# A change to a kernel

A Trainium2 kernel in raw Bass. Each change is traced through the code before it is run; then its result is given, and at the end why.

## The inputs

From the reference program:

~~~python
D_MODEL = 2048
BATCH = 1
SEQ = 128
DEPTH = 2
DEC_BATCH = 1
DEC_SEQ = 256
PAST_LEN = 128
GRID_W = 64
HEAD_DIM = 128
N_Q_HEADS = 12
N_KV_HEADS = 4
Q_PER_KV = N_Q_HEADS // N_KV_HEADS
ATTN_WIDTH = N_Q_HEADS * HEAD_DIM
KV_WIDTH = N_KV_HEADS * HEAD_DIM
WINDOW = 128
BLOCK = 128
ROPE_THETA = 10000.0
FOURIER_GROUPS = 4
FOURIER_WIDTH = D_MODEL // 4
FOURIER_GROUP_DIM = FOURIER_WIDTH // FOURIER_GROUPS
POOL_WINDOWS = (2, 4, 8, 16)
POOL_WIDTH = D_MODEL // 2
POOL_GROUP_DIM = POOL_WIDTH // len(POOL_WINDOWS)
SGU_HEADS = 4
SGU_WIDTH = D_MODEL // 2
SGU_GROUP_DIM = SGU_WIDTH // SGU_HEADS
SGU_CHUNK = 128
MIX_WIDTH = ATTN_WIDTH + FOURIER_WIDTH
IN_WIDTH = 2 * ATTN_WIDTH + 2 * KV_WIDTH + 2 * FOURIER_WIDTH
EVEN_SPLITS = (ATTN_WIDTH, ATTN_WIDTH + KV_WIDTH, ATTN_WIDTH + 2 * KV_WIDTH,
               2 * ATTN_WIDTH + 2 * KV_WIDTH, 2 * ATTN_WIDTH + 2 * KV_WIDTH + FOURIER_WIDTH)
N_ATTN_LAYERS = (DEPTH + 1) // 2
N_POOL_LAYERS = DEPTH // 2
EPS = 1e-6
def setup_inputs(seed: int = 0) -> dict:
    key = jax.random.key(seed)
    ks = jax.random.split(key, 18)
    f32 = jnp.float32
    nrm = lambda k, shp: jax.random.normal(k, shp, f32)
    d_inv = D_MODEL ** -0.5
    return {
        "x_prompt": nrm(ks[0], (BATCH, SEQ, D_MODEL)),
        "x_sample": nrm(ks[1], (DEC_BATCH, DEC_SEQ, D_MODEL)),
        "cache_k": nrm(ks[2], (DEC_BATCH, N_ATTN_LAYERS, PAST_LEN, N_KV_HEADS, HEAD_DIM)),
        "cache_v": nrm(ks[3], (DEC_BATCH, N_ATTN_LAYERS, PAST_LEN, N_KV_HEADS, HEAD_DIM)),
        "c": nrm(ks[4], (DEC_BATCH, D_MODEL)),
        "c_ctx": nrm(ks[5], (D_MODEL,)),
        "w_ada": nrm(ks[6], (DEPTH, D_MODEL, 3 * D_MODEL)) * (0.5 * d_inv),
        "b_ada": nrm(ks[7], (DEPTH, 3 * D_MODEL)) * 0.02,
        "norm_pre": 1.0 + 0.02 * nrm(ks[8], (DEPTH, D_MODEL)),
        "norm_post": 1.0 + 0.02 * nrm(ks[9], (DEPTH, D_MODEL)),
        "w_in": nrm(ks[10], (DEPTH, D_MODEL, IN_WIDTH)) * d_inv,
        "w_out": nrm(ks[11], (DEPTH, MIX_WIDTH, D_MODEL)) * (MIX_WIDTH ** -0.5),
        "attn_sink": 0.5 * nrm(ks[12], (N_ATTN_LAYERS, N_Q_HEADS)),
        "pool_w": nrm(ks[13], (N_POOL_LAYERS, len(POOL_WINDOWS), POOL_GROUP_DIM, POOL_GROUP_DIM)) * (POOL_GROUP_DIM ** -0.5),
        "pool_scale": 1.0 + 0.02 * nrm(ks[14], (N_POOL_LAYERS, POOL_WIDTH)),
        "sgu_norm": 1.0 + 0.02 * nrm(ks[15], (N_POOL_LAYERS, SGU_WIDTH)),
        "sgu_w": nrm(ks[16], (N_POOL_LAYERS, SGU_HEADS, SGU_CHUNK, SGU_CHUNK)) * (SGU_CHUNK ** -0.5),
        "sgu_b": 1.0 + 0.02 * nrm(ks[17], (N_POOL_LAYERS, SGU_HEADS, SGU_CHUNK)),
    }
def setup_inputs(seed=0):
    import zlib
    import numpy as np
    out = dict(_drawn_inputs(seed))
    spreads = {}
    factors = {'norm_pre': 2.951,
     'norm_post': 6.972,
     'attn_sink': 64.0,
     'pool_scale': 64.0,
     'sgu_norm': 58.352,
     'sgu_b': 61.271,
     'cache_k': 8.0,
     'cache_v': 8.0}
    for name, (base, spread) in spreads.items():
        noise = np.random.default_rng([zlib.crc32(name.encode()), seed]).standard_normal(out[name].shape)
        drawn = base * np.exp(spread * noise) if base else spread * noise
        out[name] = __import__('jax').numpy.asarray(drawn.astype(out[name].dtype))
    for name, factor in factors.items():
        out[name] = (out[name] * factor).astype(out[name].dtype)
    return out
~~~

## The kernel

This version passes the check below. Parts that the changes do not touch are left out, as marked.

~~~python
from contextlib import ExitStack
import concourse.bass as bass
from concourse import mybir
F32 = mybir.dt.float32
F32R = mybir.dt.float32r
ALU = mybir.AluOpType
ACT = mybir.ActivationFunctionType
AX = mybir.AxisListType
P = 128
D = 2048
TOKS = 3
NT = TOKS * P
KT = D // P
CW = 512
# ... lines 15 to 17 left out
EPS = 1e-6
SCALE = HD ** -0.5
# ... lines 20 to 26 stand in the diff
]
N_IN = len(IN_CHUNKS[0])
N_OUT = D // CW
PER_LAYER = N_IN + N_OUT
CHUNKS = [(layer, kind, col) for layer in range(2)
          for kind, col in IN_CHUNKS[layer] + [("out", CW * j) for j in range(N_OUT)]]
NTH = [sum(x[:2] == CHUNKS[c][:2] for x in CHUNKS[:c]) for c in range(len(CHUNKS))]
ROPED = {"k": 0, "q": 1}
# ... lines 35 to 48 stand in the diff
    at = {}
    def put(c, s, *entry):
        c, s = c + s // KT, s % KT
# ... lines 52 to 70 stand in the diff
            if c in (L1 - 1, 2 * L1 - 1):
                continue
            for n in range(2):
# ... lines 74 to 79 stand in the diff
                put(nxt, step * t + 2, "turn", c, t)
            if kind == "vd":
                put(nxt, step * t + 1, "evac2", c, t)
                put(nxt, step * t + 5, "mix", c, t)
    first = 3 * KT + 4
# ... lines 85 to 94 left out
        for layer in range(2):
            put(layer * L1 + N_IN, k + 1, "o", layer, 8 + k)
    for g in range(4):
        put(9, 3 + 3 * g, "dft_ctx", g)
        put(9, 4 + 3 * g, "dft_lat", g)
        put(9, 5 + 3 * g, "dft_ch", g)
        c, s = L1 + 1 + g // 2, 4 + 4 * (g % 2)
# ... lines 102 to 128 stand in the diff
    table = timetable()
# ... lines 130 to 144 stand in the diff
            size = 4
            for n in shape:
                size *= n
            if at is None:
                at = place[0]
                place[0] += (size + 31) // 32 * 32
            return nc.alloc_sbuf_tensor_at(name, [P, *shape], dt, offset=at)
        x = tensor("x", [TOKS, D])
        mixed = tensor("mixed", [TOKS, D])
        h_op = tensor("h_op", [2, KT, NT], F32R)
        region = place[0]
        qk_t = tensor("qk_t", [16, NT])
# ... lines 157 to 162 stand in the diff
        ident = tensor("ident", [P])
# ... lines 164 to 171 stand in the diff
        weight_rows = tensor("weight_rows", [CW])
        silu = tensor("silu", [2, CW])
# ... lines 174 to 181 left out
        stat = tensor("stat", [8, TOKS])
# ... lines 183 to 188 left out
        v_nat = in_area("v_nat", [TOKS, CW], 0)
# ... lines 190 to 216 left out
        bank = [ctx.enter_context(nc.psum_tensor(f"bank{i}", [P, CW], F32)) for i in range(8)]
        def acc(c, t):
            return bank[3 * (c % 2) + t]
# ... lines 220 to 229 stand in the diff
        pool_in = sem("pool_in")
        pool_w_in = [sem("pool_w_in0"), sem("pool_w_in1")]
        sgu_in = sem("sgu_in")
        stored = sem("stored")
        k_stored = sem("k_stored")
        v_stored = sem("v_stored")
# ... lines 236 to 248 stand in the diff
        neg_max_ready = sem("neg_max_ready")
        sink_shifted = sem("sink_shifted")
# ... lines 251 to 255 left out
        y_root = sem("y_root")
        x_ready = sem("x_ready")
# ... lines 258 to 264 stand in the diff
        act_own = sem("act_own")
        dve_own = sem("dve_own")
        def side_bank(e):
            return bank[6 + nth_side[e] % 2]
        def wait_full(eng, *e):
            eng.wait_ge(side_full[nth_side[e] % 2], nth_side[e] // 2 + 1)
        def wait_free(eng, *e):
            eng.wait_ge(side_free[nth_side[e] % 2], nth_side[e] // 2 + 1)
        def filled(ins, e):
            ins.then_inc(side_full[nth_side[e] % 2], 1)
        def freed(ins, e):
            ins.then_inc(side_free[nth_side[e] % 2], 1)
        def wait_acc(eng, c, t):
            if CHUNKS[c][1] in ROPED:
                eng.wait_ge(roped_ready, nth_roped[c, t] + 1)
            else:
# ... lines 281 to 290 stand in the diff
        gate_chunks = [(c, t) for c in range(len(CHUNKS)) if CHUNKS[c][1] in GATED for t in range(TOKS)]
        nth_gate = {ct: n for n, ct in enumerate(gate_chunks)}
# ... lines 293 to 297 left out
        v_chunk = next(c for c in range(len(CHUNKS)) if CHUNKS[c][1] == "v")
# ... lines 299 to 301 left out
        def gate_of(layer, k):
            kinds = (("ga", "gb"), ("gc", "gd"))[layer]
            col = k * P
            for c, (at_layer, kind, _) in enumerate(CHUNKS):
                if at_layer == layer and kind in kinds and GATED[kind] + CW * NTH[c] == col // CW * CW:
                    return c
# ... lines 308 to 316 stand in the diff
                        sp.wait_ge(ada_done, early.index(old) + 1)
                    else:
                        wait_full(sp, *ada_entry[old[1:]])
                slot = raw[:, n % RAW, :]
                if what[0] == "ada":
                    layer, third = BLOCKS[what[1]]
# ... lines 323 to 329 stand in the diff
                                 w[:, 4 * quarter:4 * quarter + 4, col:col + CW])\
                        .then_inc(raw_in[n % RAW], 16)
            for t in range(TOKS):
                sp.wait_ge(x_ready, TOKS + t + 1)
                dst = y_prompt[0] if t == 0 else y_sample[0, (t - 1) * P:t * P, :]
                sp.dma_start(dst, x[:, t, :]).then_inc(stored, 16)
            sp.wait_ge(stored, 16 * TOKS)
            sp.wait_ge(k_stored, 16)
            sp.wait_ge(v_stored, 16)
        @block.gpsimd
# ... lines 340 to 348 stand in the diff
                if n:
                    pool.wait_ge(rows_done, n)
                pool.dma_start(weight_rows[:, :], norm_rows[n]).then_inc(weight_in, 16)
            def load_pool_w(g):
                if g >= 2:
                    wait_full(pool, "pool_mix", g - 2, 1)
                pool.dma_start(pool_w_sb[:, g % 2, :, :],
# ... lines 356 to 383 stand in the diff
            pool.dma_start(sgu_w_sb[:, :, :], sgu_wt).then_inc(pool_in, 16)
# ... lines 385 to 391 left out
        def _(pe):
            def ada_products(dst, m, k, start, stop):
                n = nth_load[("ada", m, k)]
                wait_load(pe, "ada", m, k)
                for j in range(4):
                    last = pe.matmul(dst[32 * j:32 * j + 32, :], cond[:, k, :],
                                     raw[:, n % RAW, CW * j:CW * (j + 1)],
                                     start=start, stop=stop)
                return last
            def operand(layer, kind, part, k, t):
                src = o_low if kind == "out" and k < 8 else h_op
                return src[:, part, k, t * P:(t + 1) * P]
            def k_step(c, k):
# ... lines 405 to 414 stand in the diff
                hi = w_hi[:, half % WRING, k % 2, :]
# ... lines 416 to 421 left out
                if k % 2:
                    last.then_inc(mm_done, 1)
            def side_product(e):
                n = nth_side[e]
                out = side_bank(e)
# ... lines 427 to 452 stand in the diff
                    layer, k = e[1:]
# ... lines 454 to 456 left out
                elif what == "gate_y":
                    c, n_cond = e[1:]
                    layer, _, col = CHUNKS[c]
                    j = col // CW
                    pe.wait_ge(rows_done, NORM_BLOCKS.index(GATE_BLOCK[layer]) + 1)
# ... lines 462 to 468 left out
                elif what == "scores":
# ... lines 470 to 472 left out
                    wait_free(pe, "turn", first_q + g, t)
                    for s in range(1 if t == 0 else TOKS):
                        wait_free(pe, "turn", roped_chunks[0], s)
# ... lines 476 to 542 left out
                elif what == "mix":
                    c, t = e[1:]
                    pe.wait_ge(vn_ready, TOKS * NTH[c] + t + 1)
                    for i in range(2):
# ... lines 547 to 557 stand in the diff
                for e in table.get(p, ()):
# ... lines 559 to 561 left out
        def _(act):
            own = [0]
            def then_own(ins):
                own[0] += 1
                ins.then_inc(act_own, 1)
                act.wait_ge(act_own, own[0])
            def round_half(half):
                wait_load(act, "mm", half // 2)
                if half >= WRING:
                    act.wait_ge(mm_done, half - WRING + 1)
                n = nth_load["mm", half // 2]
                src = raw[:, n % RAW, (half % 2) * 2 * CW:(half % 2 + 1) * 2 * CW]
                act.activation(w_hi[:, half % WRING, :, :].rearrange("p k n -> p (k n)"), src, ACT.Copy)\
                    .then_inc(hi_ready, 1)
            def norm_x(layer):
                for t in range(TOKS):
                    if layer == 0:
                        if t == 0:
                            act.wait_ge(x_in, 16 * TOKS)
                    else:
                        act.wait_ge(x_ready, t + 1)
                    act.activation(mixed[:, t, :], x[:, t, :], ACT.Square, accum_out=stat[:, 4, t:t + 1])\
# ... lines 584 to 589 stand in the diff
            def square_y(c):
# ... lines 591 to 600 left out
            def part(e):
# ... lines 602 to 620 stand in the diff
                    wait_full(act, *e)
                    dst = (o_low if k < 8 else h_op)[:, 0, k, :]
                    act.activation(dst, side_bank(e)[:, 0:NT], ACT.Copy).then_inc(op_hi, 1)
# ... lines 624 to 677 left out
                elif what == "mix":
                    c, t = e[1:]
                    wait_full(act, *e)
                    for i in range(2):
                        h = 2 * NTH[c] + i
                        last = act.activation(mixed[:, t, 1024 + h * GROUP:1024 + (h + 1) * GROUP],
                                              side_bank(e)[:, i * GROUP:(i + 1) * GROUP], ACT.Identity,
                                              bias=sgu_b_sb[:, h:h + 1], scale=1.0)
# ... lines 686 to 693 left out
            act.dma_start(cond_in[:, :, :], cond_cols).then_inc(cond_landed, 16)
            for t in range(TOKS):
                src = x_prompt[0] if t == 0 else x_sample[0, (t - 1) * P:t * P, :]
                act.dma_start(x[:, t, :], src).then_inc(x_in, 16)
            act.wait_ge(cond_landed, 16)
# ... lines 699 to 711 stand in the diff
            def then_own(ins):
                own[0] += 1
                ins.then_inc(dve_own, 1)
                dve.wait_ge(dve_own, own[0])
            def split_half(half):
                dve.wait_ge(hi_ready, half + 1)
                n = nth_load["mm", half // 2]
                src = raw[:, n % RAW, (half % 2) * 2 * CW:(half % 2 + 1) * 2 * CW]
                hi = w_hi[:, half % WRING, :, :].rearrange("p k n -> p (k n)").bitcast(F32)
# ... lines 721 to 737 stand in the diff
                dve.wait_ge(y_squared, TOKS * N_OUT * (layer + 1))
                then_own(dve.tensor_reduce(stat[:, 0, :], sq[:, :, :], AX.X, ALU.add))
                dve.tensor_scalar(stat[:, 1, :], stat[:, 0, :], 1.0 / D, EPS, ALU.mult, ALU.add).then_inc(y_mean, 1)
                dve.wait_ge(y_root, layer + 1)
                then_own(dve.reciprocal(stat[:, 3, :], stat[:, 2, :]))
                wait_free(dve, "gate_y", layer * L1 + L1 - 1, 1)
                for t in range(TOKS):
                    dve.scalar_tensor_tensor(out=x[:, t, :], in0=mixed[:, t, :], scalar=stat[:, 3, t:t + 1],
                                             in1=x[:, t, :], op0=ALU.mult, op1=ALU.add).then_inc(x_ready, 1)
            def rotate(c, t):
                n = nth_roped[c, t]
                src = acc(c, t)
                if n:
                    prev = next(ct for ct, i in nth_roped.items() if i == n - 1)
                    wait_full(dve, "turn", *prev)
                if n == 1:
                    dve.wait_ge(k_stored, 16)
                    wait_free(dve, "h", 0, KT - 1)
                if t == 0:
                    dve.tensor_copy(roped[:, :], src[:, :]).then_inc(roped_ready, 1)
# ... lines 758 to 769 left out
                then_own(dve.tensor_tensor(roped[:, :].rearrange("p (h d) -> p h d", h=4),
                                           src[:, :].rearrange("p (h d) -> p h d", h=4), cos, ALU.mult))
# ... lines 772 to 785 stand in the diff
                        freed(dve.tensor_tensor(dst[:, :], side_bank(e)[:, :], dst[:, :], ALU.add), e)
                    if k + n == KT:
                        wait_free(dve, *e)
# ... lines 789 to 805 stand in the diff
                elif what == "o":
                    layer, k = e[1:]
                    dst = o_low if k < 8 else h_op
# ... lines 809 to 811 left out
                elif what == "scores":
# ... lines 813 to 824 left out
                    dve.tensor_scalar(neg_max[:, u:u + 1], row_max[:, u:u + 1], -SCALE, neg_sinks[:, u:u + 1],
                                      ALU.mult, ALU.min).then_inc(neg_max_ready, 1)
# ... lines 827 to 831 left out
                elif what == "denominator":
# ... lines 833 to 835 left out
                    dve.tensor_tensor(inv_sum[:, s], sinks[:, s], neg_max[:, s], ALU.add).then_inc(sink_shifted, 1)
# ... lines 837 to 926 left out
                elif what == "gate_y":
                    c, n_cond = e[1:]
                    col = CHUNKS[c][2]
# ... lines 930 to 935 left out
                elif what == "residual":
# ... lines 937 to 956 stand in the diff
    row_select = np.zeros((P, 2, P), np.float32)
    for j in range(4):
        for cond in range(2):
# ... lines 960 to 975 left out
    both = np.concatenate([c256, s256], axis=1).reshape(2, P, 4 * P).transpose(1, 0, 2).reshape(P, 8 * P)
    dft = np.concatenate([c128, s128, both, c128, -s128], axis=1)
    def pool(length, window):
        at = np.arange(length)
        lo, hi = np.clip(at - window // 2, 0, length), np.clip(at + window // 2, 0, length)
        src = np.arange(length)[:, None]
# ... lines 982 to 990 left out
def kernel(x_prompt, x_sample, cache_k, cache_v, c, c_ctx, w_ada, b_ada, norm_pre, norm_post, w_in, w_out,
# ... lines 992 to 995 left out
    def spread(row):
        out = np.zeros((P, CW), np.float32)
        for j in range(4):
            for cond in range(2):
                out[32 * j + cond] = row[CW * j:CW * (j + 1)]
        return out
    a = {name: np.asarray(v) for name, v in dict(
# ... lines 1003 to 1015 stand in the diff
        "cache_v": a["cache_v"][0, 0].reshape(P, CW),
# ... lines 1017 to 1035 left out
~~~

## The check

Each version is built for the chip and then run in the instruction-level simulator with its race detector on. The run must end, and the outputs must be finite and agree with the reference within bounds. A version can fail by a data race, a semaphore race, a deadlock, NaN or inf, wrong values, a read of memory that it has not written, or a refusal by the build. The simulator fills memory that was never written with NaN and refuses most reads of bytes that still belong to an earlier tile.

## Change 1, to the kernel above

~~~diff
--- before.py
+++ after.py
@@ -20,7 +20,7 @@
 WINDOWS = (2, 4, 8, 16)
 GROUP = 256
 IN_CHUNKS = [
-    [("k", 1536), ("v", 2048), ("q", 0), ("q", 512), ("q", 1024),
+    [("v", 2048), ("k", 1536), ("q", 0), ("q", 512), ("q", 1024),
      ("ga", 2560), ("ga", 3072), ("ga", 3584), ("ub", 4096), ("gb", 4608)],
     [("uc", 0), ("uc", 512), ("vd", 3072), ("vd", 3584), ("gc", 1024), ("gc", 1536),
      ("ud", 2048), ("ud", 2560), ("gd", 4096), ("gd", 4608)],
@@ -35,14 +35,16 @@
 GATED = {"ga": 0, "gb": ATT, "gc": 0, "gd": 1024}
 L1 = PER_LAYER
 SHIFT_COL, SCALE_COL, GATE_COL = 0, 1, 2
-BLOCKS = [(0, SCALE_COL), (0, SHIFT_COL), (0, GATE_COL), (1, SCALE_COL), (1, SHIFT_COL), (1, GATE_COL)]
-GATE_BLOCK = (2, 5)
-SCALE_BLOCK = (0, 3)
-SHIFT_BLOCK = (1, 4)
-NORM_BLOCKS = [0, 2, 3, 5]
+BLOCKS = [(0, GATE_COL), (1, SCALE_COL), (1, SHIFT_COL), (1, GATE_COL)]
+GATE_BLOCK = (0, 3)
+SCALE_BLOCK, SHIFT_BLOCK = 1, 2
+NORM_BLOCKS = [0, 1, 3]
 SEAM_ADA = 6
 WRING = 3
 RAW = 3
+QUARTERS = [(c, q) for q in range(4) for c in (0, 1)]
+QUARTERS += [(c, q) for c in range(2, len(CHUNKS)) for q in range(4)]
+NTH_QUARTER = {cq: n for n, cq in enumerate(QUARTERS)}
 def head_units():
     return [(g, t, h) for g in range(HEADS // 4) for t in range(TOKS) for h in range(4)]
 def timetable():
@@ -52,19 +54,33 @@
         at.setdefault(("at", c, s), []).append(entry)
     def pre(c, *entry):
         at.setdefault(("pre", c), []).append(entry)
-    for m in (0, 1):
-        pre(0, "cols", m)
-    for first in (0, L1):
-        layer = first // L1
-        if layer:
-            for n in range(2):
-                pre(L1, "gate_y", L1 - 1, n)
-            pre(L1, "residual", 0)
-            pre(L1, "ada", 5, 0, SEAM_ADA)
-        for k in range(3):
-            pre(first, "h", layer, k)
-        for k in range(3, KT):
-            put(first, k - 3, "h", layer, k)
+    for b in range(4):
+        n = 0
+        for w in range(2):
+            for i in range(4):
+                if b == 0:
+                    pre(0, "first_ada", b, w, i)
+                    if n == 5:
+                        pre(0, "norm", 0)
+                else:
+                    put(n // 4, 4 * (b - 1) + (n % 4) * 3 // 4, "first_ada", b, w, i)
+                n += 1
+        for k in range(4 * b, 4 * b + 2):
+            if k == 4 * b:
+                for w in range(2):
+                    (pre(0, "first_cols", b, w) if b == 0 else put(1, 4 * b - 2, "first_cols", b, w))
+            (pre(0, "h", 0, k) if b == 0 else put(1, 4 * b - 1, "h", 0, k))
+        for k in range(4 * b + 2, 4 * b + 4):
+            put(0, k - 2, "h", 0, k)
+    pre(L1, "cols", SHIFT_BLOCK)
+    for n in range(2):
+        pre(L1, "gate_y", L1 - 1, n)
+    pre(L1, "residual", 0)
+    pre(L1, "ada", GATE_BLOCK[1], 0, SEAM_ADA)
+    for k in range(3):
+        pre(L1, "h", 1, k)
+    for k in range(3, KT):
+        put(L1, k - 3, "h", 1, k)
     for c, (layer, kind, _) in enumerate(CHUNKS):
         nxt = c + 1
         if kind == "out":
@@ -74,6 +90,10 @@
                 put(nxt, n, "gate_y", c, n)
             continue
         step = {"k": 3, "q": 3, "vd": 2}.get(kind, 1)
+        if c == 0:
+            for t in range(TOKS):
+                put(1, 12 + t, "evac", c, t)
+            continue
         for t in range(TOKS):
             put(nxt, step * t, "evac", c, t)
             if kind in ROPED:
@@ -102,27 +122,27 @@
         for j in range(2):
             put(c, s + j, "pool", g, j)
             put(c, s + 2 + j, "pool_mix", g, j)
-    rows = [(m, k) for m in (2, 3, 4) for k in range(KT)]
+    rows = [(m, k) for m in range(3) for k in range(KT)]
     for n, (m, k) in enumerate(rows):
-        put(n // 4, 4 * (n % 4) + 1, "ada", m, k, 1)
+        put(2 + n // 4, 4 * (n % 4) + 3, "ada", m, k, 1)
     for n, k in enumerate(range(SEAM_ADA, KT)):
-        put(L1 + n // 4, 4 * (n % 4) + 1, "ada", 5, k, 1)
-    put(7, 15, "cols", 3)
-    put(11, 15, "cols", 4)
+        put(L1 + n // 4, 4 * (n % 4) + 3, "ada", GATE_BLOCK[1], k, 1)
+    put(10, 1, "cols", SCALE_BLOCK)
     end = len(CHUNKS)
     for n in range(2):
         pre(end, "gate_y", end - 1, n)
     pre(end, "residual", 1)
     return at
-SIDE = {"cols", "h", "gate_y", "ada", "turn", "turn_p", "pv", "scores", "o", "dft_ctx", "dft_lat",
+SIDE = {"first_ada", "first_cols", "cols", "h", "gate_y", "ada", "turn", "turn_p", "pv", "scores", "o", "dft_ctx", "dft_lat",
         "dft_ch", "pool", "pool_mix", "mix"}
 def places():
-    for c in range(len(CHUNKS) + 1):
-        yield ("pre", c)
-        if c < len(CHUNKS):
-            for s in range(KT):
-                yield ("at", c, s)
-def hybrid_step(nc, x_prompt, x_sample, cond_cols, w_ada, ada_rows, norm_rows, w_in, w_out, cache_kt,
+    for n, (c, q) in enumerate(QUARTERS):
+        if q == 0:
+            yield ("pre", c)
+        for s in range(4 * q, 4 * q + 4):
+            yield ("at", c, s)
+    yield ("pre", len(CHUNKS))
+def hybrid_step(nc, x_prompt, x_sample, cond_cols, w_ada, first_cols, ada_rows, norm_rows, w_in, w_out, cache_kt,
                 cache_v, sink_units, pool_w, pool_scale, sgu_norm, sgu_wt, sgu_bt,
                 identity, row_select, rope, window_mask, dft, pool_mats,
                 y_prompt, y_sample, new_k, new_v):
@@ -130,15 +150,22 @@
     side = [e for p in places() for e in table.get(p, ()) if e[0] in SIDE]
     nth_side = {e: n for n, e in enumerate(side)}
     assert len(nth_side) == len(side)
-    loads = [("ada", m, k) for m in (0, 1) for k in range(KT)] + [("mm", 0)]
+    loads = []
     for p in places():
-        if p[0] == "at" and p[2] % 4 == 0 and 4 * p[1] + p[2] // 4 + 1 < 4 * len(CHUNKS):
-            loads.append(("mm", 4 * p[1] + p[2] // 4 + 1))
-        loads += [("ada", e[1], e[2] + i) for e in table.get(p, ()) if e[0] == "ada" for i in range(e[3])]
-    nth_load = {x: n for n, x in enumerate(loads)}
+        if p[0] == "at" and p[2] % 4 == 0 and NTH_QUARTER[p[1], p[2] // 4] + 1 < len(QUARTERS):
+            loads.append(("mm", NTH_QUARTER[p[1], p[2] // 4] + 1))
+        for e in table.get(p, ()):
+            if e[0] == "first_ada":
+                loads.append(e)
+            if e[0] == "ada":
+                loads += [("ada", e[1], e[2] + i) for i in range(e[3])]
+        if p == ("pre", 0):
+            loads.append(("mm", 0))
+    nth_first = {x: n for n, x in enumerate(x for x in loads if x[0] == "first_ada")}
+    ring = [x for x in loads if x[0] != "first_ada"]
+    nth_load = {x: n for n, x in enumerate(ring)}
     ada_entry = {(e[1], e[2] + i): e for e in side if e[0] == "ada" for i in range(e[3])}
-    early = [("ada", m, k) for m in (0, 1) for k in range(KT)]
-    early += [("ada", e[1], e[2] + i) for e in side if e[0] == "ada" for i in range(e[3] - 1)]
+    early = [("ada", e[1], e[2] + i) for e in side if e[0] == "ada" for i in range(e[3] - 1)]
     with ExitStack() as ctx:
         place = [(nc.sbuf_base + 63) // 64 * 64]
         def tensor(name, shape, dt=F32, at=None):
@@ -157,6 +184,7 @@
         u_pool = tensor("u_pool", [TOKS, 1024], at=region)
         pooled = tensor("pooled", [8, NT], at=region + 4 * TOKS * 1024)
         o_low = tensor("o_low", [2, 8, NT], F32R, at=region)
+        raw_first = tensor("raw_first", [RAW, D], at=region)
         raw = tensor("raw", [RAW, D])
         w_hi = tensor("w_hi", [WRING, 2, CW], F32R)
         w_lo = tensor("w_lo", [WRING, 2, CW], F32R)
@@ -164,8 +192,10 @@
         row_sel = tensor("row_sel", [2, P])
         cond = tensor("cond", [KT, 32])
         cond_in = tensor("cond_in", [KT, 2])
-        scale_t = tensor("scale_t", [4, P])
-        shift_t = tensor("shift_t", [4, P])
+        scale_t = tensor("scale_t", [KT, 2])
+        shift_t = tensor("shift_t", [KT, 2])
+        first_c = tensor("first_c", [3, KT])
+        col_sum = tensor("col_sum", [2, 4, 2])
         rows = tensor("rows", [CW])
         gate = tensor("gate", [CW])
         bias_rows = tensor("bias_rows", [CW])
@@ -220,10 +250,12 @@
         def sem(name):
             return ctx.enter_context(nc.semaphore(name))
         raw_in = [sem(f"raw_in{i}") for i in range(RAW)]
+        first_raw_in = [sem(f"first_raw_in{i}") for i in range(RAW)]
         const_in = sem("const_in")
         cond_landed = sem("cond_landed")
         x_in = sem("x_in")
         attn_in = sem("attn_in")
+        first_in = sem("first_in")
         bias_in = sem("bias_in")
         weight_in = sem("weight_in")
         dft_in = sem("dft_in")
@@ -236,13 +268,13 @@
         cleared = sem("cleared")
         cond_ready = sem("cond_ready")
         ada_done = sem("ada_done")
+        first_ready = sem("first_ready")
         hi_ready = sem("hi_ready")
         lo_ready = sem("lo_ready")
         mm_done = sem("mm_done")
         acc_free = [sem("acc_free0"), sem("acc_free1")]
         side_full = [sem("side_full0"), sem("side_full1")]
         side_free = [sem("side_free0"), sem("side_free1")]
-        bias_used = sem("bias_used")
         rows_done = sem("rows_done")
         op_hi = sem("op_hi")
         roped_ready = sem("roped_ready")
@@ -258,7 +290,9 @@
         x_squared = sem("x_squared")
         x_mean = sem("x_mean")
         x_root = sem("x_root")
+        x_scale = sem("x_scale")
         xn_ready = sem("xn_ready")
+        xn_act = sem("xn_act")
         ln_var_ready = sem("ln_var_ready")
         ln_root = sem("ln_root")
         vn_ready = sem("vn_ready")
@@ -281,10 +315,14 @@
                 before = sum(CHUNKS[b][1] not in ROPED for b in range(c % 2, c, 2))
                 eng.wait_ge(acc_free[c % 2], TOKS * before + t + 1)
         def wait_chunk(eng, c):
-            eng.wait_ge(mm_done, 8 * (c + 1))
+            eng.wait_ge(mm_done, 2 * NTH_QUARTER[c, 3] + 2)
         def wait_load(eng, *what):
             n = nth_load[what]
             eng.wait_ge(raw_in[n % RAW], 16 * (n // RAW + 1))
+        def half_ahead(p):
+            if p[0] == "at" and p[2] % 2:
+                half = 2 * NTH_QUARTER[p[1], p[2] // 4] + p[2] % 4 // 2 + 2
+                return half if half < 2 * len(QUARTERS) else None
         def nth_op(kind, layer, k):
             return 2 * KT * layer + (KT if kind == "o" else 0) + k
         units = head_units()
@@ -308,9 +346,20 @@
         block = ctx.enter_context(nc.Block())
         @block.sync
         def _(sp):
-            for n, what in enumerate(loads):
+            for what in loads:
+                if what[0] == "first_ada":
+                    n = nth_first[what]
+                    if n >= RAW:
+                        wait_full(sp, *list(nth_first)[n - RAW])
+                    b, w, i = what[1:]
+                    col = (SCALE_COL, SHIFT_COL)[w] * D + b * CW
+                    sp.dma_start(raw_first[:, n % RAW, :].rearrange("p (k n) -> p k n", n=CW),
+                                 w_ada[0].rearrange("(k p) n -> p k n", p=P)[:, 4 * i:4 * i + 4, col:col + CW])\
+                        .then_inc(first_raw_in[n % RAW], 16)
+                    continue
+                n = nth_load[what]
                 if n >= RAW:
-                    old = loads[n - RAW]
+                    old = ring[n - RAW]
                     if old[0] == "mm":
                         sp.wait_ge(lo_ready, 2 * old[1] + 2)
                     elif old in early:
@@ -323,7 +372,7 @@
                     src = w_ada[layer, what[2] * P:(what[2] + 1) * P, third * D:(third + 1) * D]
                     sp.dma_start(slot, src).then_inc(raw_in[n % RAW], 16)
                 else:
-                    c, quarter = divmod(what[1], 4)
+                    c, quarter = QUARTERS[what[1]]
                     layer, kind, col = CHUNKS[c]
                     w = (w_out if kind == "out" else w_in)[layer].rearrange("(k p) n -> p k n", p=P)
                     sp.dma_start(slot.rearrange("p (k n) -> p k n", n=CW),
@@ -340,9 +389,7 @@
         def _(pool):
             pool.memset(cond[:, :, :], 0.0).then_inc(cleared, 1)
             def load_bias(m):
-                if m in (1, 2):
-                    pool.wait_ge(bias_used, m)
-                elif m:
+                if m:
                     wait_free(pool, *ada_entry[m - 1, 0])
                 pool.dma_start(bias_rows[:, :], ada_rows[m]).then_inc(bias_in, 16)
             def load_weight(n):
@@ -356,28 +403,27 @@
                                pool_w[0, g].rearrange("(a p) n -> p a n", p=P))\
                     .then_inc(pool_w_in[g % 2], 16)
             pool.dma_start(ident[:, :], identity).then_inc(const_in, 16)
-            load_bias(0)
-            load_weight(0)
+            pool.dma_start(first_c[:, :, :], first_cols).then_inc(first_in, 16)
             pool.dma_start(row_sel[:, :, :], row_select).then_inc(const_in, 16)
+            wait_full(pool, "first_ada", 3, 0, 3)
             pool.dma_start(rope_sb[:, :, :, :], rope).then_inc(attn_in, 16)
             pool.dma_start(mask_sb[:, :, :], window_mask).then_inc(attn_in, 16)
             pool.dma_start(cache_k_sb[:, :, :], cache_kt).then_inc(attn_in, 16)
             pool.dma_start(cache_v_sb[:, :], cache_v).then_inc(attn_in, 16)
             pool.dma_start(sinks[:, :], sink_units.partition_broadcast(P)).then_inc(attn_in, 16)
-            load_bias(1)
-            load_bias(2)
-            load_weight(1)
+            load_bias(0)
+            load_weight(0)
+            wait_acc(pool, v_chunk, 0)
+            pool.dma_start(new_v, v_nat[:, 0, :]).then_inc(v_stored, 16)
             pool.wait_ge(roped_ready, 1)
             pool.dma_start(new_k, roped[:, :]).then_inc(k_stored, 16)
-            load_bias(3)
-            wait_acc(pool, v_chunk, 0)
-            pool.dma_start(new_v, v_nat[:, 0, :]).then_inc(v_stored, 16)
-            load_weight(2)
-            load_bias(4)
-            load_weight(3)
+            load_bias(1)
+            load_weight(1)
+            load_bias(2)
             wait_full(pool, "pv", len(units) - 1)
             pool.dma_start(dft_sb[:, :], dft).then_inc(dft_in, 16)
-            load_bias(5)
+            load_weight(2)
+            load_bias(3)
             wait_full(pool, "dft_ch", 3)
             pool.dma_start(pool_m[:, :], pool_mats).then_inc(pool_in, 16)
             pool.dma_start(pool_s[:, :], pool_scale.partition_broadcast(P)).then_inc(pool_in, 16)
@@ -405,10 +451,10 @@
                 layer, kind, _ = CHUNKS[c]
                 if k == 0 and c >= 2:
                     wait_acc(pe, c - 2, TOKS - 1)
-                half = 8 * c + k // 2
+                half = 2 * NTH_QUARTER[c, k // 4] + k % 4 // 2
                 if k % 2 == 0:
                     pe.wait_ge(lo_ready, half + 1)
-                if c in (0, L1):
+                if c in (0, 1, L1):
                     wait_free(pe, "h", layer, k)
                 if c in (N_IN, L1 + N_IN):
                     wait_free(pe, "o", layer, k)
@@ -427,26 +473,40 @@
                 what = e[0]
                 if n >= 2:
                     pe.wait_ge(side_free[n % 2], n // 2)
-                if what == "ada":
+                if what == "first_ada":
+                    i = e[3]
+                    if e[1:] == (0, 0, 0):
+                        pe.wait_ge(cond_ready, 1)
+                    slot = nth_first[e] % RAW
+                    pe.wait_ge(first_raw_in[slot], 16 * (nth_first[e] // RAW + 1))
+                    for j in range(4):
+                        last = pe.matmul(out[32 * j:32 * j + 32, :], cond[:, 4 * i + j, :],
+                                         raw_first[:, slot, CW * j:CW * (j + 1)], start=True, stop=True)
+                elif what == "first_cols":
+                    b, w = e[1:]
+                    wait_free(pe, "first_ada", b, w, 3)
+                    pe.wait_ge(const_in, 32)
+                    for i in range(4):
+                        last = pe.transpose(out[:, i * P:(i + 1) * P], (rows, gate)[w][:, i * P:(i + 1) * P],
+                                            ident[:, :])
+                elif what == "ada":
                     m, k0, count = e[1:]
                     for k in range(k0, k0 + count):
                         last = ada_products(out, m, k, k == k0, k == k0 + count - 1)
                         if k < k0 + count - 1:
                             last.then_inc(ada_done, 1)
                 elif what == "cols":
-                    if e[1] in NORM_BLOCKS:
+                    if e[1] == SCALE_BLOCK:
                         pe.wait_ge(rows_done, NORM_BLOCKS.index(e[1]) + 1)
-                    elif e[1] == SHIFT_BLOCK[0]:
-                        pe.wait_ge(bias_used, 2)
                     else:
                         wait_free(pe, *ada_entry[e[1], KT - 1])
-                    src = gate if e[1] == SHIFT_BLOCK[0] else rows
                     for i in range(4):
-                        last = pe.transpose(out[:, i * P:(i + 1) * P], src[:, i * P:(i + 1) * P], ident[:, :])
+                        last = pe.transpose(out[:, i * P:(i + 1) * P], rows[:, i * P:(i + 1) * P], ident[:, :])
                 elif what == "h":
                     layer, k = e[1:]
                     if k == 0:
-                        pe.wait_ge(xn_ready, TOKS * (layer + 1))
+                        pe.wait_ge(xn_ready, (TOKS - 1) * (layer + 1))
+                        pe.wait_ge(xn_act, layer + 1)
                     for t in range(TOKS):
                         last = pe.transpose(out[:, t * P:(t + 1) * P], mixed[:, t, k * P:(k + 1) * P], ident[:, :])
                 elif what == "o":
@@ -547,11 +607,6 @@
                         last = pe.matmul(out[:, i * GROUP:(i + 1) * GROUP], sgu_w_sb[:, 2 * NTH[c] + i, :],
                                          v_normed[:, t, i * GROUP:(i + 1) * GROUP], start=True, stop=True)
                 filled(last, e)
-            pe.wait_ge(cond_ready, 1)
-            for m in (0, 1):
-                for k in range(KT):
-                    ada_products(bank[3 + m], m, k, k == 0, k == KT - 1).then_inc(ada_done, 1)
-            pe.wait_ge(const_in, 32)
             for p in places():
                 if p[0] == "at":
                     k_step(p[1], p[2])
@@ -584,6 +639,9 @@
                         .then_inc(x_squared, 1)
                 act.wait_ge(x_mean, layer + 1)
                 act.activation(stat[:, 6, :], stat[:, 5, :], ACT.Sqrt).then_inc(x_root, 1)
+                act.wait_ge(x_scale, layer + 1)
+                act.activation(mixed[:, TOKS - 1, :], x[:, TOKS - 1, :], ACT.Copy, scale=stat[:, 7, TOKS - 1:TOKS])\
+                    .then_inc(xn_act, 1)
             def residual_root(layer):
                 act.wait_ge(y_mean, layer + 1)
                 act.activation(stat[:, 2, :], stat[:, 1, :], ACT.Sqrt).then_inc(y_root, 1)
@@ -602,19 +660,21 @@
                 what = e[0]
                 if what == "cols":
                     wait_full(act, *e)
-                    dst = scale_t if e[1] in SCALE_BLOCK else shift_t
-                    freed(act.activation(dst[:, :, :].rearrange("p a n -> p (a n)"), side_bank(e)[:, :], ACT.Copy), e)
+                    dst = scale_t if e[1] == SCALE_BLOCK else shift_t
+                    freed(act.activation(dst[:, :, :].rearrange("p (j i) c -> p i j c", i=4),
+                                         side_bank(e)[:, :].rearrange("p (i j n) -> p i j n", i=4, j=4)[:, :, :, 0:2],
+                                         ACT.Copy), e)
                 elif what == "h":
                     layer, k = e[1:]
-                    j, i = divmod(k, 4)
-                    if k == 0:
-                        wait_free(act, "cols", SCALE_BLOCK[layer])
-                        wait_free(act, "cols", SHIFT_BLOCK[layer])
+                    if layer == 0:
+                        act.wait_ge(first_ready, 2 * (k // 4 + 1))
+                    elif k == 0:
+                        wait_free(act, "cols", SCALE_BLOCK)
+                        wait_free(act, "cols", SHIFT_BLOCK)
                     wait_full(act, *e)
                     for c_, lo_, hi_ in ((0, 0, P), (1, P, NT)):
-                        col = 32 * j + c_
                         last = act.activation(h_op[:, 0, k, lo_:hi_], side_bank(e)[:, lo_:hi_], ACT.Identity,
-                                              bias=shift_t[:, i, col:col + 1], scale=scale_t[:, i, col:col + 1])
+                                              bias=shift_t[:, k, c_:c_ + 1], scale=scale_t[:, k, c_:c_ + 1])
                     last.then_inc(op_hi, 1)
                 elif what == "o":
                     layer, k = e[1:]
@@ -699,13 +759,17 @@
             act.wait_ge(cleared, 1)
             act.activation(cond[:, :, 0:2], cond_in[:, :, :], ACT.Silu).then_inc(cond_ready, 1)
             norm_x(0)
-            for half in range(2):
-                round_half(half)
             for p in places():
+                ahead = half_ahead(p)
+                if ahead is not None and p[1] in (0, 1):
+                    round_half(ahead)
                 for e in table.get(p, ()):
                     part(e)
-                if p[0] == "at" and p[2] % 2 and 8 * p[1] + p[2] // 2 + 2 < 8 * len(CHUNKS):
-                    round_half(8 * p[1] + p[2] // 2 + 2)
+                if p == ("pre", 0):
+                    round_half(0)
+                    round_half(1)
+                if ahead is not None and p[1] not in (0, 1):
+                    round_half(ahead)
         @block.vector
         def _(dve):
             own = [0]
@@ -721,17 +785,18 @@
                 dve.tensor_tensor(w_lo[:, half % WRING, :, :].rearrange("p k n -> p (k n)"), src, hi, ALU.subtract)\
                     .then_inc(lo_ready, 1)
             def finish_rows(m, dst):
-                if m in SHIFT_BLOCK:
+                if m == SHIFT_BLOCK:
                     return
                 dve.wait_ge(weight_in, 16 * (NORM_BLOCKS.index(m) + 1))
-                dve.scalar_tensor_tensor(out=dst[:, :], in0=dst[:, :], scalar=1.0 if m in SCALE_BLOCK else 0.0,
+                dve.scalar_tensor_tensor(out=dst[:, :], in0=dst[:, :], scalar=1.0 if m == SCALE_BLOCK else 0.0,
                                          in1=weight_rows[:, :], op0=ALU.add, op1=ALU.mult).then_inc(rows_done, 1)
             def norm_x(layer):
                 dve.wait_ge(x_squared, TOKS * (layer + 1))
                 dve.tensor_scalar(stat[:, 5, :], stat[:, 4, :], 1.0 / D, EPS, ALU.mult, ALU.add).then_inc(x_mean, 1)
                 dve.wait_ge(x_root, layer + 1)
-                then_own(dve.reciprocal(stat[:, 7, :], stat[:, 6, :]))
-                for t in range(TOKS):
+                dve.reciprocal(stat[:, 7, :], stat[:, 6, :]).then_inc(x_scale, 1)
+                dve.wait_ge(x_scale, layer + 1)
+                for t in range(TOKS - 1):
                     dve.tensor_scalar(mixed[:, t, :], x[:, t, :], stat[:, 7, t:t + 1], None, ALU.mult)\
                         .then_inc(xn_ready, 1)
             def residual(layer):
@@ -772,14 +837,45 @@
                 dve.tensor_tensor(roped[:, :], roped[:, :], rope_tmp, ALU.add).then_inc(roped_ready, 1)
             def part(e):
                 what = e[0]
-                if what == "ada":
+                if what == "first_ada":
+                    b, w, i = e[1:]
+                    dst = (rows, gate)[w]
+                    wait_full(dve, *e)
+                    if i == 0:
+                        if b:
+                            wait_full(dve, "first_cols", b - 1, w)
+                        freed(dve.tensor_copy(dst[:, :], side_bank(e)[:, :]), e)
+                    else:
+                        wait_free(dve, "first_ada", b, w, i - 1)
+                        freed(dve.tensor_tensor(dst[:, :], side_bank(e)[:, :], dst[:, :], ALU.add), e)
+                elif what == "first_cols":
+                    b, w = e[1:]
+                    ks = slice(4 * b, 4 * b + 4)
+                    def both(row):
+                        return first_c[:, row, ks].unsqueeze(2).to_broadcast([P, 4, 2])
+                    wait_full(dve, *e)
+                    if b:
+                        dve.wait_ge(first_ready, 2 * b)
+                    freed(dve.tensor_reduce(col_sum[:, w, :, :],
+                                            side_bank(e)[:, :].rearrange("p (i j n) -> p i n j", i=4, j=4)[:, :, 0:2, :],
+                                            AX.X, ALU.add), e)
+                    wait_free(dve, *e)
+                    dve.wait_ge(first_in, 16)
+                    if w == 0:
+                        then_own(dve.tensor_tensor(col_sum[:, 0, :, :], col_sum[:, 0, :, :], both(0), ALU.add))
+                        dve.scalar_tensor_tensor(out=scale_t[:, ks, :], in0=col_sum[:, 0, :, :], scalar=1.0,
+                                                 in1=both(2), op0=ALU.add, op1=ALU.mult).then_inc(first_ready, 1)
+                    else:
+                        dve.tensor_tensor(shift_t[:, ks, :], col_sum[:, 1, :, :], both(1), ALU.add)\
+                            .then_inc(first_ready, 1)
+                elif what == "ada":
                     m, k, n = e[1:]
                     dst = gate if m in GATE_BLOCK else rows
                     wait_full(dve, *e)
                     if k == 0:
                         dve.wait_ge(bias_in, 16 * (m + 1))
-                        wait_full(dve, *{2: ("cols", 1), 3: ("cols", 0), 4: ("cols", 3),
-                                         5: ("gate_y", L1 - 1, 1)}[m])
+                        wait_full(dve, *{0: ("first_cols", 3, 1), 1: ("first_cols", 3, 0),
+                                         2: ("cols", SCALE_BLOCK), 3: ("gate_y", L1 - 1, 1)}[m])
                         freed(dve.tensor_tensor(dst[:, :], side_bank(e)[:, :], bias_rows[:, :], ALU.add), e)
                     else:
                         wait_free(dve, *ada_entry[m, k - 1])
@@ -789,17 +885,17 @@
                         finish_rows(m, dst)
                 elif what == "h":
                     layer, k = e[1:]
-                    j, i = divmod(k, 4)
-                    if k == 0:
-                        wait_free(dve, "cols", SCALE_BLOCK[layer])
-                        wait_free(dve, "cols", SHIFT_BLOCK[layer])
-                    elif k:
+                    if layer == 0:
+                        dve.wait_ge(first_ready, 2 * (k // 4 + 1))
+                    elif k == 0:
+                        wait_free(dve, "cols", SCALE_BLOCK)
+                        wait_free(dve, "cols", SHIFT_BLOCK)
+                    if k:
                         wait_free(dve, "h", layer, k - 1)
                     dve.wait_ge(op_hi, nth_op("h", layer, k) + 1)
                     for c_, lo_, hi_ in ((0, 0, P), (1, P, NT)):
-                        col = 32 * j + c_
                         last = dve.tensor_scalar(h_tmp[:, lo_:hi_], side_bank(e)[:, lo_:hi_],
-                                                 scale_t[:, i, col:col + 1], shift_t[:, i, col:col + 1],
+                                                 scale_t[:, k, c_:c_ + 1], shift_t[:, k, c_:c_ + 1],
                                                  ALU.mult, ALU.add)
                     then_own(last)
                     freed(dve.tensor_tensor(h_op[:, 1, k, :], h_tmp, h_op[:, 0, k, :].bitcast(F32), ALU.subtract), e)
@@ -937,20 +1033,19 @@
                     residual(e[1])
                     if e[1] == 0:
                         norm_x(1)
-            norm_x(0)
-            for m, dst in ((0, rows), (1, gate)):
-                dve.wait_ge(ada_done, KT * (m + 1))
-                dve.wait_ge(bias_in, 16 * (m + 1))
-                dve.tensor_tensor(dst[:, :], bank[3 + m][:, :], bias_rows[:, :], ALU.add).then_inc(bias_used, 1)
-                dve.wait_ge(bias_used, m + 1)
-                finish_rows(m, dst)
-            for half in range(2):
-                split_half(half)
+                elif what == "norm":
+                    norm_x(0)
             for p in places():
+                ahead = half_ahead(p)
+                if ahead is not None and p[1] in (0, 1):
+                    split_half(ahead)
                 for e in table.get(p, ()):
                     part(e)
-                if p[0] == "at" and p[2] % 2 and 8 * p[1] + p[2] // 2 + 2 < 8 * len(CHUNKS):
-                    split_half(8 * p[1] + p[2] // 2 + 2)
+                if p == ("pre", 0):
+                    split_half(0)
+                    split_half(1)
+                if ahead is not None and p[1] not in (0, 1):
+                    split_half(ahead)
 def shape_constants():
     import numpy as np
     identity = np.eye(P, dtype=np.float32)
@@ -1003,13 +1098,15 @@
         x_prompt=x_prompt, x_sample=x_sample, cache_k=cache_k, cache_v=cache_v, c=c, c_ctx=c_ctx, w_ada=w_ada,
         b_ada=b_ada, norm_pre=norm_pre, norm_post=norm_post, w_in=w_in, w_out=w_out, attn_sink=attn_sink,
         pool_w=pool_w, pool_scale=pool_scale, sgu_norm=sgu_norm, sgu_w=sgu_w, sgu_b=sgu_b).items()}
-    norms = {SCALE_BLOCK: a["norm_pre"], GATE_BLOCK: a["norm_post"]}
     arrays = {
         "x_prompt": a["x_prompt"], "x_sample": a["x_sample"],
         "cond_cols": np.stack([a["c_ctx"], a["c"][0]]).reshape(2, KT, P).transpose(2, 1, 0),
         "w_ada": a["w_ada"],
+        "first_cols": np.stack([a["b_ada"][0, D * SCALE_COL:D * (SCALE_COL + 1)],
+                                a["b_ada"][0, D * SHIFT_COL:D * (SHIFT_COL + 1)],
+                                a["norm_pre"][0]]).reshape(3, KT, P).transpose(2, 0, 1),
         "ada_rows": np.stack([spread(a["b_ada"][layer, D * third:D * (third + 1)]) for layer, third in BLOCKS]),
-        "norm_rows": np.stack([spread(next(v for ms, v in norms.items() if m in ms)[BLOCKS[m][0]])
+        "norm_rows": np.stack([spread(a["norm_pre" if m == SCALE_BLOCK else "norm_post"][BLOCKS[m][0]])
                                for m in NORM_BLOCKS]),
         "w_in": a["w_in"], "w_out": a["w_out"],
         "cache_kt": a["cache_k"][0, 0].transpose(2, 1, 0),
~~~

### Trace

1. Hunks in order.
- `IN_CHUNKS[0]`: v becomes chunk 0 and k chunk 1.
- `BLOCKS` drops to 4 entries; `QUARTERS` interleaves chunks 0 and 1.
- `timetable`: `first_ada`, `first_cols` and `norm` entries, moved `h`, `cols` and `ada`, and v's evac at (1, 12..14).
- `places` and `loads`: new order, with the first loads outside `ring`.
- Tensors: `raw_first` at `region`, smaller `scale_t`/`shift_t`, and `first_c`, `col_sum`.
- Semaphores: `first_raw_in`, `first_in`, `first_ready`, `x_scale`, `xn_act` added; `bias_used` removed.
- `wait_chunk`, `half_ahead`: new half numbering.
- sync, gpsimd, PE, ACT, DVE: matching code; ACT takes the third `mixed` row.
- Host: `first_cols`, `norm_rows`.

2. Place order. `QUARTERS` begins (0,0),(1,0),(0,1),(1,1) and goes on to (0,3),(1,3) as numbers 6 and 7; from chunk 2 the number is 4c+q. Each odd k increments `mm_done`. `wait_chunk` gives 2*6+2=14 for chunk 0, 16 for chunk 1 and 8c+8 after, all matching the places passed. Accumulators are banks 0-2 for chunk 0 and 3-5 for chunk 1; both stay open, in different banks, and side products use 6 and 7. Closed.

3. Is each `h` made before its k step? Block 0: h 0,1 in pre 0, h 2,3 at (0,0),(0,1), before `k_step(0,2)`. Block 1: the w=0 parts sit at (0,0),(0,0),(0,1),(0,2), the w=1 parts at the same steps of chunk 1, `first_cols` at (1,2), h 4,5 at (1,3), h 6,7 at (0,4),(0,5). `k_step(0,4)` follows (1,3). Block 3: `first_cols` at (1,10), h 12,13 at (1,11), h 14,15 at (0,12),(0,13), before k=14. In (1,4b-2) the last `first_ada` is put before `first_cols`. `if c in (0, 1, L1)` gives chunk 1 its wait. Closed.

4. Can the weight ring stall? Halves 0 and 1 are rounded after the pre 0 entries. An odd step in half H prepares H+2, and ACT then waits `mm_done >= H`, which earlier places satisfy. At (0,3), half 3 needs `mm_done` 1, and PE reaches that with h 0,1. At (1,1), half 4 needs 2, after (0,3). Preparing before `part` in chunks 0 and 1 therefore waits only on places whose side work ACT and DVE have already served. The order stays continuous at (1,15) to (2,1), since every odd step still gives exactly one half.

5. sync order: eight first loads, mm 0, mm 1, four first loads, mm 2, four more, mm 3. mm 3 waits `lo_ready` 2, produced after pre 0. First load 3 waits the full of number 0; load 8 waits number 5. All needed work lies at earlier places. PE, in pre 0, needs no mm weight. The last ring loads at pre L1 are six ada slices; the fourth waits `ada_done` through `early`, and PE increments it for all but the last of a group, 5 in all. The removed first 32 increments leave together with their 32 entries in `early`. Closed.

6. Does `raw_first` fit and stay exclusive? It is 3*2048*4 = 24576 bytes, equal to `qk_t`, 16*384*4 = 24576. Each slot is overwritten after `wait_full` of its last reader, and each has its own semaphore with one DMA in flight, counted in full 16s as the Trainium skill's DMA page asks. The first `qk_t` writes follow k's turn at (2,2); the turn's full follows the last first matmul at (1,10), and the TensorE page says matmuls complete in program order. Closed.

7. Values of the first blocks. `raw_first` holds K rows 4i+j in 512-column piece j; the product goes to partitions 32j..32j+31, each its own quadrant with `start=True`. The zero-region rule is per bank and quadrant, so these do not clear each other. `cond` has 32 columns, cleared beyond two, so all 128 rows are written. DVE sums over i into `rows`/`gate`. The transpose puts 32j+cond in each 128-column group, and the reduction over j gives [P, 4, 2] with k=4b+i. `first_cols` on the host reshapes to [P, 3, KT], matching. Scale is (sum + bias + 1) * norm; shift is sum + bias. Closed.

8. Are the shared buffers ordered? For i>0 DVE waits the free of i-1. A new block waits the full of `first_cols` b-1. PE waits the free of i=3 before transposing. `col_sum` is rewritten only after `first_ready` 2b, and its reduction is waited on through the side free. The h readers wait `first_ready` 2(k//4+1). Then m=0 into `gate` waits `first_cols` (3,1), m=1 into `rows` waits (3,0), m=2 waits `cols` 1, and m=3 waits the last `gate_y`. Closed.

9. Layer 1 columns. m=0,1,2 occupy chunks 2-5, 6-9, 10-13 at steps 3,7,11,15. Scale cols at (10,1) precede ada (2,0) at (10,3); shift cols are in pre 14 after (13,15). The ACT copy reads (i,j,0:2) and writes k=4j+i, three free dimensions on both sides. `rows_done` gives 1, 2, 3 for m=0,1,3 as the waits want. Nothing removed is still awaited.

10. gpsimd queue. Rope and cache wait for the first entry (3,0,3) at (0,10), used from chunk 2. Bias 0 precedes ada (0,0) at (2,3). `new_v` waits evac at (1,12), then `new_k` waits the first rotate; rotate n=1 waits `k_stored`, with nothing in the queue waiting on rotate 1 before it. Weight 1 waits chunk 5. Weight 2 waits (9,15) after dft was issued, and pool matrices follow bias 3, after (10,3). No cycle.

11. Early v evac. `acc_free[0]` is 1..3 for chunk 0, and `wait_acc(pe, 0, 2)` asks 3 before chunk 2. Does `v_nat`, in the shared area, hit a live h scratch? The address lines are left out, but if its evac waits for its chunk, `mm_done` 14 lies behind `k_step(0,15)`, which waited h 15's free, so h scratch and `mixed` are finished. The evac body is left out and not judged.

12. Norm. ACT squares, DVE waits `x_squared` 3, forms the mean and reciprocal, and ACT waits `x_scale` before writing `mixed[:, 2, :]`. ACT's own earlier square write is ordered through `x_squared` and `x_mean`. DVE writes rows 0 and 1. PE waits `xn_ready` 2(layer+1) and `xn_act`. `cond_ready` is raised before ACT blocks on `x_mean`, and DVE reaches `norm` after six first products, which need nothing from ACT beyond `cond_ready`. `Copy` with a [P,1] scale: the Trainium skill's ScalarE page gives scale as an immediate or per-partition pointer. Closed.

13. Space shrinks: the two tables lose 2*1920 bytes, and 192+128 are added.

14. Weighing: no fault found. The riskiest new access is `raw_first` over `qk_t`, closed by the PE order between the last `first_ada` and the turn's `wait_full`. Residual doubt lies in the left-out evac, area and `first_q` lines. The forecast is a pass.

Verdict before the run: it passes the check (chance of passing: 83 in 100).

### Result

The version passed the check.

## Why change 1 passed

A near version deadlocked:

~~~text
DeadlockException: Deadlock detected!
simulate(): machine quiescent with 39 timeline(s) still parked — deadlock:
  core 0 I-128: parked on SemWait { wait: SyncWait { sync_type: semaphore, id: 123, ant_name: Some("lo_ready"), wait_mode: sem_ge_imm, wait_value: Some(4), wait_reg: None }, receive_overhead_ns: 0 }
  core 0 I-542: parked on SemWait { wait: SyncWait { sync_type: semaphore, id: 125, ant_name: Some("acc_free0"), wait_mode: sem_ge_imm, wait_value: Some(1), wait_reg: None }, receive_overhead_ns: 8 }
[cut]
~~~

From that version to this one (the hunks that bear on the fault; 7 others are left out):

~~~diff
--- before.py
+++ after.py
@@ -61,11 +61,13 @@
                 if b == 0:
                     pre(0, "first_ada", b, w, i)
+                    if n == 5:
+                        pre(0, "norm", 0)
                 else:
-                    put(n // 4, 4 * (b - 1) + n % 4, "first_ada", b, w, i)
+                    put(n // 4, 4 * (b - 1) + (n % 4) * 3 // 4, "first_ada", b, w, i)
                 n += 1
         for k in range(4 * b, 4 * b + 2):
             if k == 4 * b:
                 for w in range(2):
-                    (pre(0, "first_cols", b, w) if b == 0 else put(1, 4 * b - 1, "first_cols", b, w))
+                    (pre(0, "first_cols", b, w) if b == 0 else put(1, 4 * b - 2, "first_cols", b, w))
             (pre(0, "h", 0, k) if b == 0 else put(1, 4 * b - 1, "h", 0, k))
         for k in range(4 * b + 2, 4 * b + 4):
@@ -160,5 +162,7 @@
         if p == ("pre", 0):
             loads.append(("mm", 0))
-    nth_load = {x: n for n, x in enumerate(loads)}
+    nth_first = {x: n for n, x in enumerate(x for x in loads if x[0] == "first_ada")}
+    ring = [x for x in loads if x[0] != "first_ada"]
+    nth_load = {x: n for n, x in enumerate(ring)}
     ada_entry = {(e[1], e[2] + i): e for e in side if e[0] == "ada" for i in range(e[3])}
     early = [("ada", e[1], e[2] + i) for e in side if e[0] == "ada" for i in range(e[3] - 1)]
@@ -181,4 +185,5 @@
         pooled = tensor("pooled", [8, NT], at=region + 4 * TOKS * 1024)
         o_low = tensor("o_low", [2, 8, NT], F32R, at=region)
+        raw_first = tensor("raw_first", [RAW, D], at=region)
         raw = tensor("raw", [RAW, D])
         w_hi = tensor("w_hi", [WRING, 2, CW], F32R)
@@ -246,4 +251,5 @@
             return ctx.enter_context(nc.semaphore(name))
         raw_in = [sem(f"raw_in{i}") for i in range(RAW)]
+        first_raw_in = [sem(f"first_raw_in{i}") for i in range(RAW)]
         const_in = sem("const_in")
         cond_landed = sem("cond_landed")
@@ -339,11 +347,20 @@
         @block.sync
         def _(sp):
-            for n, what in enumerate(loads):
+            for what in loads:
+                if what[0] == "first_ada":
+                    n = nth_first[what]
+                    if n >= RAW:
+                        wait_full(sp, *list(nth_first)[n - RAW])
+                    b, w, i = what[1:]
+                    col = (SCALE_COL, SHIFT_COL)[w] * D + b * CW
+                    sp.dma_start(raw_first[:, n % RAW, :].rearrange("p (k n) -> p k n", n=CW),
+                                 w_ada[0].rearrange("(k p) n -> p k n", p=P)[:, 4 * i:4 * i + 4, col:col + CW])\
+                        .then_inc(first_raw_in[n % RAW], 16)
+                    continue
+                n = nth_load[what]
                 if n >= RAW:
-                    old = loads[n - RAW]
+                    old = ring[n - RAW]
                     if old[0] == "mm":
                         sp.wait_ge(lo_ready, 2 * old[1] + 2)
-                    elif old[0] == "first_ada":
-                        wait_full(sp, *old)
                     elif old in early:
                         sp.wait_ge(ada_done, early.index(old) + 1)
@@ -351,11 +368,5 @@
                         wait_full(sp, *ada_entry[old[1:]])
                 slot = raw[:, n % RAW, :]
-                if what[0] == "first_ada":
-                    b, w, i = what[1:]
-                    col = (SCALE_COL, SHIFT_COL)[w] * D + b * CW
-                    sp.dma_start(slot.rearrange("p (k n) -> p k n", n=CW),
-                                 w_ada[0].rearrange("(k p) n -> p k n", p=P)[:, 4 * i:4 * i + 4, col:col + CW])\
-                        .then_inc(raw_in[n % RAW], 16)
-                elif what[0] == "ada":
+                if what[0] == "ada":
                     layer, third = BLOCKS[what[1]]
                     src = w_ada[layer, what[2] * P:(what[2] + 1) * P, third * D:(third + 1) * D]
@@ -408,8 +420,9 @@
             load_bias(1)
             load_weight(1)
+            load_bias(2)
             wait_full(pool, "pv", len(units) - 1)
             pool.dma_start(dft_sb[:, :], dft).then_inc(dft_in, 16)
-            load_bias(2)
             load_weight(2)
+            load_bias(3)
             wait_full(pool, "dft_ch", 3)
             pool.dma_start(pool_m[:, :], pool_mats).then_inc(pool_in, 16)
@@ -465,8 +478,9 @@
                     if e[1:] == (0, 0, 0):
                         pe.wait_ge(cond_ready, 1)
-                    wait_load(pe, *e)
+                    slot = nth_first[e] % RAW
+                    pe.wait_ge(first_raw_in[slot], 16 * (nth_first[e] // RAW + 1))
                     for j in range(4):
                         last = pe.matmul(out[32 * j:32 * j + 32, :], cond[:, 4 * i + j, :],
-                                         raw[:, nth_load[e] % RAW, CW * j:CW * (j + 1)], start=True, stop=True)
+                                         raw_first[:, slot, CW * j:CW * (j + 1)], start=True, stop=True)
                 elif what == "first_cols":
                     b, w = e[1:]
@@ -1013,6 +1034,10 @@
                     if e[1] == 0:
                         norm_x(1)
-            norm_x(0)
+                elif what == "norm":
+                    norm_x(0)
             for p in places():
+                ahead = half_ahead(p)
+                if ahead is not None and p[1] in (0, 1):
+                    split_half(ahead)
                 for e in table.get(p, ()):
                     part(e)
@@ -1020,6 +1045,5 @@
                     split_half(0)
                     split_half(1)
-                ahead = half_ahead(p)
-                if ahead is not None:
+                if ahead is not None and p[1] not in (0, 1):
                     split_half(ahead)
 def shape_constants():
~~~

The riskiest place is the order of loads against the DVE work that frees weight slots.

In the near version the first products shared the three-slot ring `raw`. Its loads ran: eight `first_ada` (0-7), mm 0 (8), mm 1 (9), then `first_ada` (1,0,0) to (1,0,3) as 10-13. Load 12, for (1,0,2), reuses mm 1's slot, so sync waits `lo_ready` 2*1+2 = 4, the count in the message (I-128, likely this wait). The fourth `lo_ready` comes from half 3, which DVE splits at (0,3) after its `part` entries. But DVE first waits the full of (1,0,2) at (0,2), which PE cannot produce without load 12. That closes the cycle. The parked `acc_free0` 1 is likely Pool's `wait_acc(pool, v_chunk, 0)`, a follower.

Splitting before `part` would not alone break it, since (0,2) still precedes (0,3). What does is `ring = [x for x in loads if x[0] != "first_ada"]` with `raw_first` and `first_raw_in`: a first load waits only `wait_full(sp, *list(nth_first)[n - RAW])`.

The near version also lacks `load_bias(3)`; its `bias_in` stops at 48 while block 3 waits 64, a second hang by the code, not run. The rule comes from the code: no load may wait for work queued behind its own consumer.

On a chip. No chip run of this version is shown, and a pass in the simulator leaves that open.

The trace in hindsight. Step 5 decided it: the first loads' own waits are only on earlier first products, mm 3's own wait is only `lo_ready` 2, and all work needed ahead of a load in sync's queue lies at earlier places. Step 4 supports it by placing each half, and step 10 includes bias 3.

Step 5 is false in "The last ring loads at pre L1 are six ada slices": slices 6 to 15 and the later mm loads follow; its wait count of 5 is right. Step 13 is false in "192+128 are added": `col_sum` is 2*4*2*4 = 64 bytes, so 192+64.

Step 11 rested on the left-out evac body and area offsets; step 14 named these and `first_q` as doubts. The pass settles them for the simulator only.

To carry over. When new loads join a slot ring that another engine frees, number the loads and check that each slot's release stands, in the releasing engine's program, before anything that needs the new load. Check also that every block's wait count has its matching DMA.
